# Moving the second tile's input RMS norm (square pass, root, inversion) within the start-up schedule of the ScalarE and VectorE programs

A Trainium2 kernel in raw Bass, reviewed for correctness before it was run.

## The reference

~~~python
import jax, jax.numpy as jnp
from jax import lax
import numpy as np
D_MODEL = 1024
BATCH = 1
SEQ = 1024
DEPTH = 1
DEC_BATCH = 8
DEC_SEQ = 16
PAST_LEN = 256
CHUNK = 64
HEAD_DIM = 64
ATTN_SCALE = HEAD_DIM ** -0.5
NEG_INF = -1e30
EPS = 1e-6
A_HEADS = 8
A_WIDTH = A_HEADS * HEAD_DIM
A_BACK_CHUNKS = 8
A_PAST = A_BACK_CHUNKS * CHUNK
A_BAND = (A_BACK_CHUNKS + 1) * CHUNK
REL_CLIP = 256
REL_SIZE = (CHUNK - 1) + REL_CLIP + 1
B_HEADS = 8
B_KV_HEADS = 2
B_GROUP = B_HEADS // B_KV_HEADS
B_WIDTH = B_HEADS * HEAD_DIM
B_KV_WIDTH = B_KV_HEADS * HEAD_DIM
B_WINDOW = 128
B_BACK_CHUNKS = B_WINDOW // CHUNK
B_PAST = B_BACK_CHUNKS * CHUNK
B_BAND = (B_BACK_CHUNKS + 1) * CHUNK
MIX_WIDTH = A_WIDTH + B_WIDTH
IN_WIDTH = 3 * A_WIDTH + B_WIDTH + 2 * B_KV_WIDTH
PEER_HEADS = 8
N_KEYS = 128
N_EXPERTS = N_KEYS * N_KEYS
PEER_TOPK = 16
D_KEY = 256
D_HALF = D_KEY // 2
PEER_BLOCK = 128
kernel_name = "hymba_chunk_band_swa_peer_stream_step"
def rms_norm(x, g):
    xf = x.astype(jnp.float32)
    y = xf * lax.rsqrt(jnp.mean(xf * xf, axis=-1, keepdims=True) + EPS)
    return (y * g.astype(jnp.float32)).astype(x.dtype)
def project(hn, w_in):
    z = hn @ w_in
    cuts = [A_WIDTH, 2 * A_WIDTH, 3 * A_WIDTH, 3 * A_WIDTH + B_WIDTH,
            3 * A_WIDTH + B_WIDTH + B_KV_WIDTH]
    qa, ka, va, qb, kb, vb = jnp.split(z, cuts, axis=-1)
    lead = hn.shape[:-1]
    return (qa.reshape(*lead, A_HEADS, HEAD_DIM),
            ka.reshape(*lead, A_HEADS, HEAD_DIM),
            va.reshape(*lead, A_HEADS, HEAD_DIM),
            qb.reshape(*lead, B_KV_HEADS, B_GROUP, HEAD_DIM),
            kb.reshape(*lead, B_KV_HEADS, HEAD_DIM),
            vb.reshape(*lead, B_KV_HEADS, HEAD_DIM))
def chunk_band(t, n_back):
    b, s = t.shape[:2]
    nc = s // CHUNK
    pad = [(0, 0), (n_back * CHUNK, 0)] + [(0, 0)] * (t.ndim - 2)
    tc = jnp.pad(t, pad).reshape(b, nc + n_back, CHUNK, *t.shape[2:])
    return jnp.concatenate([tc[:, j:j + nc] for j in range(n_back + 1)], axis=2)
def band_valid(nc, n_back):
    kc = jnp.arange(nc)[:, None] - n_back + jnp.arange((n_back + 1) * CHUNK)[None, :] // CHUNK
    return kc >= 0
def band_mask(qpos, kpos, n_back):
    qc = qpos[:, None] // CHUNK
    kc = kpos[None, :] // CHUNK
    return (kc <= qc) & (kc >= qc - n_back)
def rel_pos_bias(rel_bias, dist):
    idx = jnp.clip(dist, -(CHUNK - 1), REL_CLIP) + (CHUNK - 1)
    return rel_bias[:, idx].astype(jnp.float32)
def alibi_bias(dist):
    slopes = 2.0 ** (-(8.0 / B_HEADS) * jnp.arange(1, B_HEADS + 1, dtype=jnp.float32))
    return -slopes[:, None, None] * jnp.abs(dist).astype(jnp.float32)[None]
def sink_softmax(scores, sinks):
    s = sinks.astype(jnp.float32)[:, None, None]
    m = jnp.maximum(jnp.max(scores, axis=-1, keepdims=True), s)
    e = jnp.exp(scores - m)
    return e / (jnp.sum(e, axis=-1, keepdims=True) + jnp.exp(s - m))
def sample_positions(t, l):
    qpos = PAST_LEN + jnp.arange(t)
    kpos = jnp.concatenate([PAST_LEN - l + jnp.arange(l), qpos])
    return qpos, kpos
def attn_a_prompt(q, k, v, rel_bias):
    b, s = q.shape[:2]
    nc = s // CHUNK
    qc = q.reshape(b, nc, CHUNK, A_HEADS, HEAD_DIM)
    kband = chunk_band(k, A_BACK_CHUNKS)
    vband = chunk_band(v, A_BACK_CHUNKS)
    sc = jnp.einsum('bcqhd,bckhd->bchqk', qc, kband,
                    preferred_element_type=jnp.float32) * ATTN_SCALE
    dist = A_PAST + jnp.arange(CHUNK)[:, None] - jnp.arange(A_BAND)[None, :]
    sc = sc + rel_pos_bias(rel_bias, dist)
    valid = band_valid(nc, A_BACK_CHUNKS)
    sc = jnp.where(valid[None, :, None, None, :], sc, NEG_INF)
    p = jax.nn.softmax(sc, axis=-1).astype(v.dtype)
    o = jnp.einsum('bchqk,bckhd->bcqhd', p, vband)
    return o.reshape(b, s, A_WIDTH)
def attn_b_prompt(q, k, v, sinks):
    b, s = q.shape[:2]
    nc = s // CHUNK
    qc = q.reshape(b, nc, CHUNK, B_KV_HEADS, B_GROUP, HEAD_DIM)
    kband = chunk_band(k, B_BACK_CHUNKS)
    vband = chunk_band(v, B_BACK_CHUNKS)
    sc = jnp.einsum('bcqngd,bcsnd->bcngqs', qc, kband,
                    preferred_element_type=jnp.float32) * ATTN_SCALE
    sc = sc.reshape(b, nc, B_HEADS, CHUNK, B_BAND)
    dist = B_PAST + jnp.arange(CHUNK)[:, None] - jnp.arange(B_BAND)[None, :]
    sc = sc + alibi_bias(dist)
    valid = band_valid(nc, B_BACK_CHUNKS)
    sc = jnp.where(valid[None, :, None, None, :], sc, NEG_INF)
    p = sink_softmax(sc, sinks).reshape(b, nc, B_KV_HEADS, B_GROUP, CHUNK, B_BAND)
    o = jnp.einsum('bcngqs,bcsnd->bcqngd', p.astype(v.dtype), vband)
    return o.reshape(b, s, B_WIDTH)
def attn_a_sample(q, k, v, ck, cv, rel_bias):
    b, t = q.shape[:2]
    l = ck.shape[1]
    kk = jnp.concatenate([ck.astype(k.dtype), k], axis=1)
    vv = jnp.concatenate([cv.astype(v.dtype), v], axis=1)
    qpos, kpos = sample_positions(t, l)
    dist = qpos[:, None] - kpos[None, :]
    sc = jnp.einsum('bqhd,bkhd->bhqk', q, kk,
                    preferred_element_type=jnp.float32) * ATTN_SCALE
    sc = sc + rel_pos_bias(rel_bias, dist)[None]
    sc = jnp.where(band_mask(qpos, kpos, A_BACK_CHUNKS)[None, None], sc, NEG_INF)
    p = jax.nn.softmax(sc, axis=-1).astype(v.dtype)
    o = jnp.einsum('bhqk,bkhd->bqhd', p, vv)
    return o.reshape(b, t, A_WIDTH)
def attn_b_sample(q, k, v, ck, cv, sinks):
    b, t = q.shape[:2]
    l = ck.shape[1]
    kk = jnp.concatenate([ck.astype(k.dtype), k], axis=1)
    vv = jnp.concatenate([cv.astype(v.dtype), v], axis=1)
    qpos, kpos = sample_positions(t, l)
    dist = qpos[:, None] - kpos[None, :]
    sc = jnp.einsum('bqngd,bsnd->bngqs', q, kk,
                    preferred_element_type=jnp.float32) * ATTN_SCALE
    sc = sc.reshape(b, B_HEADS, t, l + t) + alibi_bias(dist)[None]
    sc = jnp.where(band_mask(qpos, kpos, B_BACK_CHUNKS)[None, None], sc, NEG_INF)
    p = sink_softmax(sc, sinks).reshape(b, B_KV_HEADS, B_GROUP, t, l + t)
    o = jnp.einsum('bngqs,bsnd->bqngd', p.astype(v.dtype), vv)
    return o.reshape(b, t, B_WIDTH)
def merge_heads(oa, ob, ga, gb, w_out):
    return jnp.concatenate([rms_norm(oa, ga), rms_norm(ob, gb)], axis=-1) @ w_out
def peer_ffn(xn, w_query, sub_keys, expert_u, expert_v):
    shape = xn.shape
    xt = xn.reshape(-1, D_MODEL)
    n = xt.shape[0]
    nb = -(-n // PEER_BLOCK)
    xt = jnp.pad(xt, ((0, nb * PEER_BLOCK - n), (0, 0))).reshape(nb, PEER_BLOCK, D_MODEL)
    def block(xb):
        q = (xb @ w_query).reshape(PEER_BLOCK, PEER_HEADS, 2, D_HALF)
        s = jnp.einsum('thpd,hpkd->thpk', q, sub_keys,
                       preferred_element_type=jnp.float32)
        sv, si = lax.top_k(s, PEER_TOPK)
        cand = sv[:, :, 0, :, None] + sv[:, :, 1, None, :]
        cidx = si[:, :, 0, :, None] * N_KEYS + si[:, :, 1, None, :]
        cand = cand.reshape(PEER_BLOCK, PEER_HEADS, PEER_TOPK * PEER_TOPK)
        cidx = cidx.reshape(PEER_BLOCK, PEER_HEADS, PEER_TOPK * PEER_TOPK)
        fv, fi = lax.top_k(cand, PEER_TOPK)
        eidx = jnp.take_along_axis(cidx, fi, axis=-1)
        g = jax.nn.softmax(fv, axis=-1)
        u = expert_u[eidx]
        a = jnp.einsum('thkd,td->thk', u, xb, preferred_element_type=jnp.float32)
        w = (g * jax.nn.gelu(a, approximate=False)).astype(xb.dtype)
        return jnp.einsum('thk,thkd->td', w, expert_v[eidx])
    out = lax.map(block, xt).reshape(nb * PEER_BLOCK, D_MODEL)[:n]
    return out.reshape(shape)
def setup_inputs(seed: int = 0) -> dict:
    key = jax.random.key(seed)
    ks = jax.random.split(key, 20)
    f32 = jnp.float32
    la = min(A_PAST, PAST_LEN)
    lb = min(B_WINDOW, PAST_LEN)
    def nrm(k, shape, scale):
        return jax.random.normal(k, shape, f32) * scale
    return {
        "x_prompt": nrm(ks[0], (BATCH, SEQ, D_MODEL), 1.0),
        "x_sample": nrm(ks[1], (DEC_BATCH, DEC_SEQ, D_MODEL), 1.0),
        "cache_a_k": nrm(ks[2], (DEPTH, DEC_BATCH, la, A_HEADS, HEAD_DIM), 1.0),
        "cache_a_v": nrm(ks[3], (DEPTH, DEC_BATCH, la, A_HEADS, HEAD_DIM), 1.0),
        "cache_b_k": nrm(ks[4], (DEPTH, DEC_BATCH, lb, B_KV_HEADS, HEAD_DIM), 1.0),
        "cache_b_v": nrm(ks[5], (DEPTH, DEC_BATCH, lb, B_KV_HEADS, HEAD_DIM), 1.0),
        "norm1_g": 1.0 + nrm(ks[6], (DEPTH, D_MODEL), 0.02),
        "w_in": nrm(ks[7], (DEPTH, D_MODEL, IN_WIDTH), D_MODEL ** -0.5),
        "rel_bias": nrm(ks[8], (DEPTH, A_HEADS, REL_SIZE), 0.1),
        "sinks": nrm(ks[9], (DEPTH, B_HEADS), 0.5),
        "out_norm_a_g": 1.0 + nrm(ks[10], (DEPTH, A_WIDTH), 0.02),
        "out_norm_b_g": 1.0 + nrm(ks[11], (DEPTH, B_WIDTH), 0.02),
        "w_out": nrm(ks[12], (DEPTH, MIX_WIDTH, D_MODEL), MIX_WIDTH ** -0.5),
        "norm2_g": 1.0 + nrm(ks[13], (DEPTH, D_MODEL), 0.02),
        "w_query": nrm(ks[14], (DEPTH, D_MODEL, PEER_HEADS * D_KEY), D_MODEL ** -0.5),
        "sub_keys": nrm(ks[15], (DEPTH, PEER_HEADS, 2, N_KEYS, D_HALF), D_HALF ** -0.5),
        "expert_u": nrm(ks[16], (DEPTH, N_EXPERTS, D_MODEL), D_MODEL ** -0.5),
        "expert_v": nrm(ks[17], (DEPTH, N_EXPERTS, D_MODEL), PEER_HEADS ** -0.5),
        "norm_f_g": 1.0 + nrm(ks[18], (D_MODEL,), 0.02),
    }
def reference(x_prompt, x_sample, cache_a_k, cache_a_v, cache_b_k, cache_b_v,
              norm1_g, w_in, rel_bias, sinks, out_norm_a_g, out_norm_b_g, w_out,
              norm2_g, w_query, sub_keys, expert_u, expert_v, norm_f_g):
    hp = x_prompt
    hs = x_sample
    la_p = min(A_PAST, x_prompt.shape[1])
    lb_p = min(B_WINDOW, x_prompt.shape[1])
    ak_p, av_p, bk_p, bv_p = [], [], [], []
    ak_s, av_s, bk_s, bv_s = [], [], [], []
    for l in range(DEPTH):
        qa, ka, va, qb, kb, vb = project(rms_norm(hp, norm1_g[l]), w_in[l])
        oa = attn_a_prompt(qa, ka, va, rel_bias[l])
        ob = attn_b_prompt(qb, kb, vb, sinks[l])
        hp = hp + merge_heads(oa, ob, out_norm_a_g[l], out_norm_b_g[l], w_out[l])
        hp = hp + peer_ffn(rms_norm(hp, norm2_g[l]), w_query[l], sub_keys[l],
                           expert_u[l], expert_v[l])
        ak_p.append(ka[:, -la_p:])
        av_p.append(va[:, -la_p:])
        bk_p.append(kb[:, -lb_p:])
        bv_p.append(vb[:, -lb_p:])
        qa, ka, va, qb, kb, vb = project(rms_norm(hs, norm1_g[l]), w_in[l])
        oa = attn_a_sample(qa, ka, va, cache_a_k[l], cache_a_v[l], rel_bias[l])
        ob = attn_b_sample(qb, kb, vb, cache_b_k[l], cache_b_v[l], sinks[l])
        hs = hs + merge_heads(oa, ob, out_norm_a_g[l], out_norm_b_g[l], w_out[l])
        hs = hs + peer_ffn(rms_norm(hs, norm2_g[l]), w_query[l], sub_keys[l],
                           expert_u[l], expert_v[l])
        ak_s.append(ka)
        av_s.append(va)
        bk_s.append(kb)
        bv_s.append(vb)
    y_prompt = rms_norm(hp, norm_f_g)
    y_sample = rms_norm(hs, norm_f_g)
    return (y_prompt, y_sample,
            jnp.stack(ak_p), jnp.stack(av_p), jnp.stack(bk_p), jnp.stack(bv_p),
            jnp.stack(ak_s), jnp.stack(av_s), jnp.stack(bk_s), jnp.stack(bv_s))
_drawn_inputs = setup_inputs
def setup_inputs(seed=0):
    import zlib
    import numpy as np
    out = dict(_drawn_inputs(seed))
    spreads = {}
    factors = {'out_norm_a_g': 9.629, 'out_norm_b_g': 9.61, 'norm2_g': 8.95, 'norm_f_g': 8.414}
    for name, (base, spread) in spreads.items():
        noise = np.random.default_rng([zlib.crc32(name.encode()), seed]).standard_normal(out[name].shape)
        drawn = base * np.exp(spread * noise) if base else spread * noise
        out[name] = __import__('jax').numpy.asarray(drawn.astype(out[name].dtype))
    for name, factor in factors.items():
        out[name] = (out[name] * factor).astype(out[name].dtype)
    return out
~~~

## The kernel before

This version passed the check below.

Parts that the change does not touch are left out, as marked.

~~~python
import concourse.bass as bass
from concourse import mybir
from concourse.alu_op_type import AluOpType as ALU
from contextlib import ExitStack
F32 = mybir.dt.float32
U32 = mybir.dt.uint32
BF16 = mybir.dt.bfloat16
ACT = mybir.ActivationFunctionType
AX_X = mybir.AxisListType.X
P = 128
D = 1024
KD = D // P
HD = 64
H = 8
AW = H * HD
NT_PROMPT = 8
NT = 9
W_IN = 3 * AW + AW + 4 * HD
A_BLK = 5
A_KEYS = A_BLK * P
B_KEYS = 2 * P
STREAMS = 8
FR = 16
CA = 256
CB = 128
EPS = 1e-6
SCALE = HD ** -0.5
NEG = -1e30
LOWEST = -3.0e38
NKEYS = 128
TOPK = 16
ROWS = [TOPK // (i + 1) for i in range(TOPK)]
CAND = sum(ROWS)
SLOTS = H * TOPK
RING = 10
FIRST_BLOCK = 4
QSP = 2
FOURS = SLOTS // 4
COLLECT_AT, SQUARES_AT, FINISH_AT = 0, 4, 5
STEP_LENGTH = {"halves": 4, "sums": 6, "best": 3, "experts": 6}
SELECTION = []
# ... lines 42 to 64 left out
PE_AT, ACT_AT, DVE_AT = {}, {}, {}
# ... lines 66 to 69 left out
PE_AT[True][1] = [("x2T",)]
ACT_AT[True][0], ACT_AT[True][2] = [("norm",)], [("x2T",)]
DVE_AT[True][0], DVE_AT[True][1] = [("norm",)], [("split_high",), ("split_low",)]
PE_EARLY = {30: [("x2T",)], 31: [("q", 0, 0)]}
ACT_EARLY = {29: [("norm",)], 31: [("x2T",)]}
DVE_EARLY = {29: [("norm",)]}
FIRST_SHARE = (20, 26, 26, 10, 10, 10, 10, 48)
FIRST_LEAD = (0, 6, 6, 6, 6, 6, 6, 0)
FIRST_AT = {b: ([], []) for b in range(8)}
# ... lines 79 to 84 left out
ARENA = 56000
V_RING, VB_RING = 6, 3
Z_IN = 3 * AW + P
BLOCKS = (0, 1, 3, 4, 2)
PIECES = range(5)
FILL = ((2, 4), (2, 4), (4, 2), (2, 4), (2, 2), (2, 2), (2, 2), (2, 2))
FILL_SAMPLE = ((2, 6), (2, 6), (2, 6), (2, 6), (2, 6), (0, 0), (0, 0), (0, 0))
# ... lines 92 to 97 left out
OUT_ORDER = ((1, 0, 2), (1, 1, 3), (0, 0, 6), (0, 1, 7))
OUT_ORDER_SAMPLE = ((1, 0, 0), (1, 1, 1), (0, 0, 6), (0, 1, 7))
S_A, S_B = slice(0, CA + FR), slice(CA + 2 * FR, CA + 3 * FR + CB)
S_KEYS = S_B.stop
# ... lines 102 to 130 left out
def build(nc, ins, outs):
# ... lines 132 to 134 left out
    h_dram = nc.dram_tensor("h_scratch", (NT * P, D), F32, kind="Internal").ap()
    ctx = ExitStack()
    with ctx:
        def sem(name):
            return ctx.enter_context(nc.semaphore(name))
        PS = ctx.enter_context(nc.psum_tensor("PS", [P, 8, 512], F32))
        ident_t = ctx.enter_context(nc.sbuf_tensor("ident", [P, P], F32))
        ident = ident_t[:, :]
        eps = ctx.enter_context(nc.sbuf_tensor("eps", [P, 1], F32))[:, :]
        arena_t = ctx.enter_context(nc.sbuf_tensor("arena", [P, ARENA], F32))
# ... lines 145 to 162 left out
        RING_AT = shared_top
# ... lines 164 to 179 left out
        STATE_AT = top[0]
# ... lines 181 to 204 left out
        EARLY_AT = top[0]
        v_0, vb_0, vb_1 = carve(AW), carve(P), carve(P)
        top[0] += 3
        ROWS_AT = top[0]
# ... lines 209 to 216 left out
        PT, OA, OB, OB_SAMPLE, SSQ, UNIT = 4, 6, 2, 7, 5, 7
        Q_FIRST, K_FIRST = 2, 3
# ... lines 219 to 337 left out
        ACC, Q_BANK, K_BANK = 0, 6, 7
# ... lines 339 to 376 left out
        with nc.Block() as block:
# ... lines 378 to 455 left out
                sp.wait_ge(kv_stored, 16 * 14)
                load_new_values(0)
                load_keys(1)
                load_cached_values(1)
                load_new_values(1)
                load_query_weights(2)
                load_query_weights(3)
                store_h(NT_PROMPT - 1)
                for b in range(2, STREAMS + 2):
                    if b < STREAMS:
                        sp.wait_ge(ds_psum, b - 1)
                        load_keys(b)
                    if b >= 4:
                        sp.wait_ge(do_psum, b - 3)
                        load_cached_values(b - 2)
                        load_new_values(b - 2)
                store_h(NT_PROMPT)
                for t in range(1, 3):
                    sp.dma_start(hb[t], h_dram[t * P:(t + 1) * P, :]).then_inc(h_in[t], 16)
                sp.dma_start(gf_bc, gf[0:1, :].broadcast_to([P, D])).then_inc(gf_in, 16)
                for t in range(NT):
                    if t >= 1:
                        store(t - 1)
                        if t + 2 < NT:
                            sp.wait_ge(y_stored, 16 * t)
                            sp.dma_start(hb[(t + 2) % 3], h_dram[(t + 2) * P:(t + 3) * P, :])\
                              .then_inc(h_in[(t + 2) % 3], 16)
                store(NT - 1)
                sp.wait_ge(y_stored, 16 * NT)
            @block.gpsimd
            def _(pool):
                ch = Chain(pool, pool_chain)
                ch.mark(pool.memset(ident, 0.0))
                ch.settle()
                pool.memset(eps, EPS).then_inc(ident_ready, 1)
                pool.wait_ge(ident_ready, 1)
                pool.affine_select(out=ident, in_=ident, compare_op=ALU.not_equal, fill=1.0, base=0,
                                   pattern=[[-1, P]], channel_multiplier=1).then_inc(ident_ready, 1)
                pool.wait_ge(ident_ready, 2)
                def gain(t):
                    if t == 0:
                        pool.wait_ge(g1_in, 16)
                    pool.wait_ge(xT_loaded, 16 * (t + 1))
                    pool.tensor_tensor(xT, xT, g1_sb.unsqueeze(2).broadcast_to([P, KD, P]), ALU.mult).then_inc(xT_ready, 1)
                gain(0)
                pool.memset(ones, 1.0).then_inc(masks, 1)
                pool.wait_ge(masks, 1)
                pool.memset(qT[:, KD * P:KD * P + FR], 0.0).then_inc(masks, 1)
                pool.wait_ge(masks, 2)
                pool.wait_ge(const_in, 16 * 5)
                pool.memset(bias_a_sb[0:64, :, A_KEYS - 64:A_KEYS], NEG).then_inc(masks, 1)
                pool.wait_ge(masks, 3)
                pool.memset(bias_a_sb[64:P, :, 0:64], NEG).then_inc(masks, 1)
                pool.wait_ge(masks, 4)
                for t in range(1, NT):
                    gain(t)
                pool.wait_ge(kv_stored, 16 * 14)
                pool.wait_ge(wo_psum, 4 * NT_PROMPT)
                pool.iota(rank, pattern=[[1, CAND]], base=0, channel_multiplier=0,
                          allow_small_or_imprecise_dtypes=True).then_inc(rank_ready, 1)
                pool.wait_ge(rank_ready, 1)
                ch.mark(pool.memset(pick, 0.0))
                ch.settle()
                for i, z in enumerate(wz):
                    pool.memset(z, 0.0).then_inc(zeros_ready, 1)
                    pool.wait_ge(zeros_ready, i + 1)
                pool.affine_select(out=pick, in_=pick, compare_op=ALU.not_equal, fill=1.0, base=0,
                                   pattern=[[-1, P]], channel_multiplier=1).then_inc(pick_ready, 1)
                pool.wait_ge(pick_ready, 1)
                for t in range(NT):
                    pool.wait_ge(routed, t + 1)
                    for o in range(SLOTS):
                        n = t * SLOTS + o
                        tok = 32 * (o % 4) + o // 4
                        r = n % RING
                        if n == 0:
                            pool.wait_ge(do_psum, STREAMS)
                            pool.wait_ge(ssq_psum, NT)
                        if n == RING - FIRST_BLOCK:
                            pool.wait_ge(wo_psum, 4 * NT)
                        if n >= RING and (n - RING) % 4 == 0:
                            pool.wait_ge(four_used, (n - RING) // 4 + 1)
                        pool.indirect_dma_start(
                            out=uv[r], out_offset=None, in_=experts,
                            in_offset=bass.IndirectOffsetOnAxis(ap=expert_T[t % 2][:, tok:tok + 1], axis=0))\
                            .then_inc(uv_in[r], 16)
            @block.scalar
            def _(act):
                def norm(t):
                    act.wait_ge(x_in[t % 3], 16 * (t // 3) + 16)
                    if t >= 2:
                        act.wait_ge(ssq_psum, t - 1)
                    act.activation(xn_flat, x_sb[t % 3], ACT.Square, accum_out=ss[:, 0:1]).then_inc(ss_ready, 1)
                    act.wait_ge(ss_ready, t + 1)
                    act.activation(rstd[:, 0:1], ss[:, 0:1], ACT.Sqrt, bias=eps, scale=1.0 / D).then_inc(rms_ready, 1)
                def piece(t, k):
                    c, scale, bank = BLOCKS[k], rstd[:, 0:1], unit(t, k)
                    act.wait_ge(proj_psum, 5 * t + k + 1)
                    if k == 0:
                        act.wait_ge(rstd_ready, t + 1)
                    if c == 1 and t >= 5:
                        act.wait_ge(kv_stored, 32 * (t - 4) if t < NT_PROMPT else 16 * 10)
                    if c in (2, 4) and t >= 2:
                        act.wait_ge(o_psum, 8 * (t - 1))
                    if c == 2:
                        act.activation(v_ring[t % V_RING], PS[:, bank, :], ACT.Copy, scale=scale).then_inc(z_ready, 1)
                    elif c == 4:
                        act.activation(vb_ring[t % VB_RING], PS[:, bank, P:2 * P], ACT.Copy, scale=scale)
                        act.activation(z[:, 3 * AW:Z_IN], PS[:, bank, 0:P], ACT.Copy, scale=scale).then_inc(z_ready, 1)
                    else:
                        at = {0: 0, 1: AW, 3: 2 * AW}[c]
                        act.activation(z[:, at:at + AW], PS[:, bank, :], ACT.Copy, scale=scale).then_inc(z_ready, 1)
                def queries(t):
                    for i, (bank, half) in enumerate(((0, 0), (PT, 1))):
                        act.wait_ge(qkT_psum, 4 * t + 2 * i + 1)
                        act.mul(qT[:, 4 * P * half:4 * P * (half + 1)], PS[:, bank, :], SCALE).then_inc(qT_ready, 1)
                def exps(t, m):
                    w = width(t, m)
                    for h in range(2):
                        c = 2 * m + h
                        act.wait_ge(nm_ready, 8 * t + m + 1)
                        act.activation(sc[2 * (m % 2) + h][:, 0:w], sc[2 * (m % 2) + h][:, 0:w], ACT.Exp,
                                       bias=nm[:, c:c + 1], accum_out=den[:, c:c + 1]).then_inc(e_ready, 1)
                    if m >= 4:
                        act.wait_ge(sd_ready, 4 * t + m - 3)
                        act.activation(es[:, 2 * m - 8:2 * m - 6], sd[:, 2 * m - 8:2 * m - 6], ACT.Exp).then_inc(es_ready, 1)
                def evacuate(t, m):
                    w = min(width(t, m), 4 * P)
                    for h in range(2):
                        act.wait_ge(pT_psum, 16 * t + 2 * m + h + 1)
                        act.wait_ge(o_psum, 8 * t + m)
                        act.copy(pT[:, h, 0:w // P, :].rearrange("p a b -> p (a b)"), PS[:, PT + h, 0:w]).then_inc(pT_ready, 1)
                def evacuate_own(t, m):
                    act.wait_ge(own_psum, owns(8 * t + m))
                    act.copy(pT[:, :, A_BLK - 1, :], PS[:, PT, 0:2 * P].rearrange("p (a b) -> p a b", a=2))\
                       .then_inc(own_ready, 1)
                def output(t, g, bank):
                    if t < NT_PROMPT:
                        act.wait_ge(o_psum, 8 * t + 4 + 4 * g)
                    else:
                        act.wait_ge(do_psum, STREAMS)
                    if t:
                        act.wait_ge(wo_psum, 4 * t)
                    half = slice(4 * g, 4 * g + 4)
                    act.copy(oT[:, half, :].rearrange("p a b -> p (a b)"), PS[:, bank, :]).then_inc(oT_ready, 1)
                    act.wait_ge(oT_ready, 2 * t + g + 1)
                    squares_of = xn if t < NT_PROMPT else sq_s
                    act.activation(squares_of[:, half, :], oT[:, half, :], ACT.Square).then_inc(sq_ready, 1)
                def out_rms(t):
                    act.wait_ge(sso_ready, t + 1)
                    act.activation(rstd[:, 1:3], ss[:, 1:3], ACT.Sqrt, bias=eps, scale=1.0 / AW).then_inc(rmso_ready, 1)
                def stream(b):
                    for r in range(2):
                        s = sc_s[2 * (b % 2) + r]
                        for g, cols in enumerate((S_A, S_B)):
                            c = 4 * (b % 2) + 2 * g + r
                            act.wait_ge(dnm_ready, b + 1)
                            act.activation(s[:, cols], s[:, cols], ACT.Exp, bias=nm[:, c:c + 1],
                                           accum_out=den[:, c:c + 1]).then_inc(de_ready, 1)
                    p = 2 * (b % 2)
                    act.wait_ge(dsd_ready, b + 1)
                    act.activation(es[:, p:p + 2], sd[:, p:p + 2], ACT.Exp).then_inc(des_ready, 1)
                def stream_turned(b):
                    for r in range(2):
                        act.wait_ge(dpT_psum, 2 * b + r + 1)
                        if b:
                            act.wait_ge(do_psum, b)
                        act.copy(pT[:, r, 0:3, :].rearrange("p a b -> p (a b)"), PS[:, PT + r, 0:3 * P]).then_inc(dpT_ready, 1)
                        act.copy(pT[0:48, r, 3, :], PS[0:48, PT + r, 3 * P:4 * P]).then_inc(dpT_ready, 1)
                def stream_normalise(b):
                    q = b % 2
                    act.wait_ge(drcp_ready, b + 1)
                    for r in range(2):
                        for g, cols in enumerate((S_A, S_B)):
                            w, c = sc_s[2 * q + r][:, cols], 4 * q + 2 * g + r
                            act.activation(w, w, ACT.Copy, scale=rcp[:, c:c + 1]).then_inc(dp_ready, 1)
                def route(t, step, k=0):
                    p = t % 2
                    queries_in, keys_in = (Q_FIRST, K_FIRST) if t == 0 else (Q_BANK, K_BANK)
                    if step == "norm":
                        act.wait_ge(h_in[t % 3], 16 * (t // 3) + 16)
                        act.activation(x2 if t else x2T_flat, hb[t % 3], ACT.Square, accum_out=ss2[:, 0:1]).then_inc(ss2_ready, 1)
                        act.wait_ge(ss2_ready, t + 1)
                        act.activation(rstd2[:, 0:1], ss2[:, 0:1], ACT.Sqrt, bias=eps, scale=1.0 / D)\
                           .then_inc(rms2_ready, 1)
                    if step == "x2T":
                        act.wait_ge(x2T_psum, t + 1)
                        act.copy(x2T_flat, flat(PT if t == 0 else Q_BANK)).then_inc(x2T_ready, 1)
                    if step == "q":
                        act.wait_ge(q_psum, 4 * t + k + 1)
                        act.copy(qT2.rearrange("p a b -> p (a b)"), PS[:, queries_in, :]).then_inc(q_ready, 1)
                    if step == "keys":
                        act.wait_ge(key_psum, 4 * t + k + 1)
                        if t == 0 and k == 0:
                            act.wait_ge(h_stored, 16 * NT_PROMPT)
                        if 4 * t + k >= 2:
                            act.wait_ge(halves_done, 4 * t + k - 1)
                        at = 4 * (k % 2)
                        act.copy(s_sb[:, at:at + 4, :].rearrange("p a b -> p (a b)"), PS[:, keys_in, :])\
                           .then_inc(key_ready, 1)
                    if step == "gates":
                        act.wait_ge(g_shift, t + 1)
                        act.activation(gate, gate, ACT.Exp).then_inc(g_exp, 1)
                    if step == "turned":
                        act.wait_ge(turn_psum, 2 * t + 2)
                        act.copy(gate_T[p], PS[:, keys_in, 0:P]).then_inc(gate_T_ready, 1)
                        act.wait_ge(gate_T_ready, t + 1)
                def squares(t):
                    act.wait_ge(acc_free, t + 1)
                    act.wait_ge(split_ready, 3 * min(t + 3, NT))
                    act.wait_ge(x2T_psum, min(t + 3, NT))
                    act.activation(x2, hb[t % 3], ACT.Square, accum_out=ss2[:, 1:2]).then_inc(ssf_ready, 1)
                    act.wait_ge(ssf_ready, t + 1)
                    act.activation(rstd2[:, 1:2], ss2[:, 1:2], ACT.Sqrt, bias=eps, scale=1.0 / D)\
                       .then_inc(rmsf_ready, 1)
                act.wait_ge(ident_ready, 2)
                norm(0)
                for k in PIECES:
                    piece(0, k)
                queries(0)
                norm(1)
                for t in range(NT_PROMPT):
                    exps(t, 0)
                    for m in range(8):
                        if m < 7:
                            exps(t, m + 1)
                        if m == 4:
                            output(t, 0, OA)
                        for k in ends(t, m, 0):
                            piece(t + 1, k)
                        evacuate(t, m)
                        for k in ends(t, m, 1):
                            piece(t + 1, k)
                        if has_own(t, m):
                            evacuate_own(t, m)
                    output(t, 1, OB)
                    queries(t + 1)
                    if t + 1 == NT_PROMPT:
                        route(0, "norm")
                    out_rms(t)
                    if t + 2 < NT:
                        norm(t + 2)
                route(0, "x2T")
                stream(0)
                stream_normalise(0)
                route(0, "q", 0)
                for b in range(STREAMS):
                    if b + 1 < STREAMS:
                        stream(b + 1)
                    stream_turned(b)
                    if b < 4:
                        route(0, "keys", b)
                    if b + 1 < STREAMS:
                        stream_normalise(b + 1)
                    if b < 3:
                        route(0, "q", b + 1)
                output(NT_PROMPT, 0, OA)
                output(NT_PROMPT, 1, OB_SAMPLE)
                route(0, "gates")
                out_rms(NT_PROMPT)
                route(0, "turned")
                act.wait_ge(zeros_ready, 2)
                for t in range(NT):
                    for f in range(FOURS):
                        if t + 1 < NT:
                            for step, *k in ACT_AT[t == 0].get(f, ()):
                                route(t + 1, step, *k)
                        if t + 2 < NT:
                            for step, *k in ACT_EARLY.get(f, ()):
                                route(t + 2, step, *k)
                        if t and f == SQUARES_AT:
                            squares(t - 1)
                        n = t * FOURS + f
                        act.wait_ge(dots_ready, 4 * n + 4)
                        act.activation(a_gelu[n % 2], a_dot[n % 2], ACT.Gelu).then_inc(gelu_ready, 1)
                        act.wait_ge(gelu_ready, n + 1)
                        if n >= 2:
                            act.wait_ge(four_used, n - 1)
                        for g in range(4):
                            tok = 32 * g + f
                            act.activation(wz[n % 2][:, g, 31:32], a_gelu[n % 2][:, g:g + 1], ACT.Copy,
                                           scale=gate_T[t % 2][:, tok:tok + 1]).then_inc(wgt_ready, 1)
                squares(NT - 1)
            @block.vector
            def _(dve):
                ch = Chain(dve, dve_chain)
                def norm(t):
                    dve.wait_ge(rms_ready, t + 1)
                    if t:
                        dve.wait_ge(z_ready, 5 * t)
                    invert_rms(dve, ch, rstd[:, 0:1], ss[:, 0:1], newton[:, :, 0:1], D)
                    dve.sem_inc(rstd_ready, 1)
                def keys(t):
                    slot = slice(t * P, (t + 1) * P)
                    k_to = k_all[:, :, slot] if t < NT_PROMPT else k_new
                    dve.wait_ge(qkT_psum, 4 * t + 2)
                    dve.tensor_copy(k_to, PS[:, 1, :].rearrange("p (a b) -> p a b", a=4)).then_inc(kT_ready, 1)
                    dve.wait_ge(qkT_psum, 4 * t + 4)
                    dve.tensor_copy(kb_all[:, slot] if t < NT_PROMPT else kb_new, PS[:, SSQ, 0:P]).then_inc(kT_ready, 1)
                def out_rms(t):
                    dve.wait_ge(ssq_psum, t + 1)
                    dve.tensor_copy(ss[:, 1:3], PS[:, SSQ, 2 * P:2 * P + 2]).then_inc(sso_ready, 1)
                    dve.wait_ge(rmso_ready, t + 1)
                    invert_rms(dve, ch, rstd[:, 1:3], ss[:, 1:3], newton, AW)
                def residual(t, i):
                    group, half, bank = out_place(t, i)
                    cols = slice(512 * half, 512 * half + 512)
                    dve.wait_ge(wo_psum, 4 * t + i + 1)
                    if i >= 2:
                        dve.wait_ge(h_ready, 4 * t + 2)
# ... lines 766 to 844 left out
                def route(t, step, k=0, h=0):
                    p = t % 2
                    hs = slice(QSP * k, QSP * (k + 1))
                    if step == "norm":
                        if t == 0:
                            dve.wait_ge(g2_in, 16)
# ... lines 851 to 856 left out
                    if step == "split_high":
                        dve.wait_ge(x2_ready, t + 1)
                        dve.tensor_copy(parts[p][0], x2).then_inc(split_ready, 1)
                        dve.wait_ge(split_ready, 3 * t + 1)
                        ch.mark(dve.tensor_tensor(left, x2, parts[p][0], ALU.subtract))
                    if step == "split_low":
                        ch.settle()
                        dve.tensor_copy(parts[p][1], left).then_inc(split_ready, 1)
                        dve.wait_ge(split_ready, 3 * t + 2)
                        dve.tensor_tensor(parts[p][2], left, parts[p][1], ALU.subtract).then_inc(split_ready, 1)
                    if step == "halves":
                        l = 4 * k + h
                        if h == 0:
                            dve.wait_ge(key_ready, 4 * t + k + 1)
                            ch.pass_on()
                        top16(sv[:, l, :], s_left, s_sb[:, 4 * (k % 2) + h, :], si_u[:, l, :])
                        ch.settle()
                        if h == 3:
                            dve.sem_inc(halves_done, 1)
                    if step == "sums":
                        ch.mark(dve.tensor_copy(si[:, 4 * k:4 * k + 4, :], si_u[:, 4 * k:4 * k + 4, :]))
                        ch.settle()
                        si4 = si.rearrange("p (h two) k -> p h two k", two=2)
                        sv4 = sv.rearrange("p (h two) k -> p h two k", two=2)
                        ch.mark(dve.tensor_scalar(si4[:, hs, 0, :], si4[:, hs, 0, :], float(NKEYS), None, ALU.mult))
                        ch.settle()
                        at = 0
                        for i, w in enumerate(ROWS):
                            if w == 1 and i and ROWS[i - 1] == 1:
                                continue
                            m = ROWS.count(1) if w == 1 else 1
                            for dst, v4 in ((cand, sv4), (expert_of, si4)):
                                if w == 1:
                                    a = v4[:, hs, 0, i:i + m]
                                    b = v4[:, hs, 1, 0:1].broadcast_to([P, QSP, m])
                                else:
                                    a = v4[:, hs, 0, i:i + 1].broadcast_to([P, QSP, w])
                                    b = v4[:, hs, 1, 0:w]
                                ch.mark(dve.tensor_tensor(dst[:, hs, at:at + w * m], a, b, ALU.add))
                            at += w * m
                        assert at == CAND
                        ch.settle()
                    if step == "best":
                        l = QSP * k + h
                        top16(fv[:, l, :], c_left, cand[:, l, :], fi_u[:, l, :])
                        ch.settle()
                    if step == "experts":
                        l = QSP * k + h
                        ch.mark(dve.tensor_copy(fi[:, l, :], fi_u[:, l, :]))
                        ch.settle()
                        ch.mark(dve.tensor_tensor(onehot, rank.unsqueeze(1).broadcast_to([P, TOPK, CAND]),
                                                  fi[:, l, :].unsqueeze(2).broadcast_to([P, TOPK, CAND]), ALU.is_equal))
                        ch.settle()
                        ch.mark(dve.tensor_tensor(onehot, onehot,
                                                  expert_of[:, l, :].unsqueeze(1).broadcast_to([P, TOPK, CAND]), ALU.mult))
                        ch.settle()
                        dve.tensor_reduce(eidx[:, TOPK * l:TOPK * (l + 1)], onehot, AX_X, ALU.add)\
                           .then_inc(eidx_ready, 1)
                        dve.wait_ge(eidx_ready, H * t + l + 1)
                    if step == "shift":
                        dve.tensor_tensor(gate.rearrange("p (h k) -> p h k", h=H), fv,
                                          fv[:, :, 0:1].broadcast_to([P, H, TOPK]), ALU.subtract).then_inc(g_shift, 1)
                    if step == "gates":
                        g3 = gate.rearrange("p (h k) -> p h k", h=H)
                        dve.wait_ge(g_exp, t + 1)
                        ch.mark(dve.tensor_reduce(gden, g3, AX_X, ALU.add))
                        ch.settle()
                        ch.mark(dve.reciprocal(gden, gden))
                        ch.settle()
                        dve.tensor_tensor(g3, g3, gden.unsqueeze(2).broadcast_to([P, H, TOPK]), ALU.mult)\
                           .then_inc(gate_ready, 1)
                        ch.restart()
                    if step == "turned":
                        dve.wait_ge(turn_psum, 2 * t + 1)
                        dve.tensor_copy(expert_T[p], PS[:, Q_FIRST if t == 0 else Q_BANK, 0:P]).then_inc(routed, 1)
                def collect(t):
                    dve.wait_ge(four_used, FOURS * (t + 1))
                    dve.tensor_tensor(hb[t % 3], PS[:, ACC:ACC + 2, :].rearrange("p a b -> p (a b)"), hb[t % 3], ALU.add)\
                       .then_inc(acc_free, 1)
                def finish(t):
                    dve.wait_ge(rmsf_ready, t + 1)
                    if t == 0:
                        dve.wait_ge(gf_in, 16)
                    invert_rms(dve, ch, rstd2[:, 1:2], ss2[:, 1:2], newton2, D)
                    ch.restart()
                    dve.scalar_tensor_tensor(out=hb[t % 3], in0=hb[t % 3], scalar=rstd2[:, 1:2], in1=gf_bc,
                                             op0=ALU.mult, op1=ALU.mult).then_inc(y_ready, 1)
                norm(0)
                keys(0)
                norm(1)
                dve.wait_ge(const_in, 16 * 5)
                dve.wait_ge(masks, 4)
                for t in range(NT_PROMPT):
                    if t:
                        residual(t - 1, 2)
                    reduce(t, 0)
                    if t:
                        residual(t - 1, 3)
                    for m in range(8):
                        normalise(t, m)
                        if m < 7:
                            reduce(t, m + 1)
                        if t == 0 and m == 3:
                            dve.wait_ge(w_out_in, 16)
                            for k in range(KD):
                                dve.tensor_scalar(w_out_sb[:, k, :], w_out_sb[:, k, :], g_ab_sb[:, k:k + 1], None, ALU.mult)\
                                   .then_inc(gw_ready, 1)
                    keys(t + 1)
                    out_rms(t)
                    if t + 1 == NT_PROMPT:
                        route(0, "norm")
                    residual(t, 0)
                    residual(t, 1)
                    if t + 2 < NT:
                        norm(t + 2)
                    ch.restart()
                residual(NT_PROMPT - 1, 2)
                dve.wait_ge(bias_s_in, 16)
                stream(0)
                residual(NT_PROMPT - 1, 3)
                stream_reciprocals(0)
                route(0, "split_high")
                route(0, "split_low")
                dve.wait_ge(rank_ready, 1)
                for b in range(STREAMS):
                    if b + 1 < STREAMS:
                        stream(b + 1)
                    for step, *k in FIRST_AT[b][0]:
                        route(0, step, *k)
                    if b + 1 < STREAMS:
                        stream_reciprocals(b + 1)
                    for step, *k in FIRST_AT[b][1]:
                        route(0, step, *k)
                route(0, "shift")
                out_rms(NT_PROMPT)
                route(0, "turned")
                route(0, "gates")
                for i in range(4):
                    residual(NT_PROMPT, i)
                for t in range(NT):
                    for f in range(FOURS):
                        n = t * FOURS + f
                        for i in range(4):
                            dot(t, 4 * f + i)
                            if t and f == COLLECT_AT and i == 1:
                                collect(t - 1)
                            if t and f == FINISH_AT and i == 0:
                                finish(t - 1)
                        if t + 1 < NT:
                            for step, *k in DVE_AT[t == 0].get(f, ()):
                                route(t + 1, step, *k)
                        if t + 2 < NT:
                            for step, *k in DVE_EARLY.get(f, ()):
                                route(t + 2, step, *k)
                collect(NT - 1)
                finish(NT - 1)
            @block.tensor
            def _(pe):
                def tr(bank, k, src):
                    return pe.transpose(PS[:, bank, k * P:(k + 1) * P], src, ident)
                def project(t, k, j):
                    c = BLOCKS[k]
                    if t == 0:
                        if j % 4 == 0:
                            pe.wait_ge(w_in_in[c][j // 4], 16)
                    if j == 0:
                        if k:
                            if t or k >= 2:
                                pe.wait_ge(z_ready, 5 * t + k if t else k - 1)
                        else:
                            pe.wait_ge(xT_ready, t + 1)
                            if t >= 2:
                                pe.wait_ge(h_ready, 4 * (t - 1))
                                pe.wait_ge(z_ready, 5 * t)
                    w = min(512, W_IN - 512 * c)
                    mm = pe.matmul(PS[:, unit(t, k), 0:w], xT[:, j, :], w_in_sb[:, j, 512 * c:512 * c + w],
                                   start=(j == 0), stop=(j == KD - 1))
                    if j == KD - 1:
                        mm.then_inc(proj_psum, 1)
                def turn_qk(t):
                    pe.wait_ge(z_ready, 5 * t + 4)
                    if t:
                        pe.wait_ge(s_read, 16 * t)
                        pe.wait_ge(pT_ready, 16 * t)
                    for bank, z0 in ((0, 0), (1, AW), (PT, 2 * AW)):
                        for k in range(4):
# ... lines 1043 to 1325 left out
def kernel(x_prompt, x_sample, cache_a_k, cache_a_v, cache_b_k, cache_b_v, norm1_g, w_in, rel_bias, sinks,
# ... lines 1327 to 1380 left out
    for name, a in arrays.items():
        a = np.ascontiguousarray(a)
        sent[f"in_{name}"] = a
        ins.append(nc.dram_tensor(f"in_{name}", a.shape, mb.dt.from_np(a.dtype), kind="ExternalInput").ap())
    shapes = [(1024, 1024), (128, 1024), (512, 512), (512, 512), (128, 128), (128, 128),
              (128, 512), (128, 512), (128, 128), (128, 128)]
    outs = [nc.dram_tensor(f"out_{i}", s, mb.dt.float32, kind="ExternalOutput").ap() for i, s in enumerate(shapes)]
# ... lines 1388 to 1393 left out
~~~

## The change

Before the first attention tile, ScalarE sits idle while it waits for the last projection block of tile 0. The change splits `norm(t)` into `norm_squares` and `norm_root`, and runs tile 1's square pass in that gap. The root stays after `queries(0)`, because `rstd` still scales the last block of tile 0. On VectorE the inversion for tile 1 moves behind `reduce(0, 0)`, so that the first score reduction, and with it the first exponentials, no longer waits for it.

~~~diff
--- before.py
+++ after.py
@@ -541,12 +541,16 @@
                             .then_inc(uv_in[r], 16)
             @block.scalar
             def _(act):
                 def norm(t):
+                    norm_squares(t)
+                    norm_root(t)
+                def norm_squares(t):
                     act.wait_ge(x_in[t % 3], 16 * (t // 3) + 16)
                     if t >= 2:
                         act.wait_ge(ssq_psum, t - 1)
                     act.activation(xn_flat, x_sb[t % 3], ACT.Square, accum_out=ss[:, 0:1]).then_inc(ss_ready, 1)
+                def norm_root(t):
                     act.wait_ge(ss_ready, t + 1)
                     act.activation(rstd[:, 0:1], ss[:, 0:1], ACT.Sqrt, bias=eps, scale=1.0 / D).then_inc(rms_ready, 1)
                 def piece(t, k):
                     c, scale, bank = BLOCKS[k], rstd[:, 0:1], unit(t, k)
@@ -671,10 +675,12 @@
                 act.wait_ge(ident_ready, 2)
                 norm(0)
                 for k in PIECES:
                     piece(0, k)
+                    if k == 3:
+                        norm_squares(1)
                 queries(0)
-                norm(1)
+                norm_root(1)
                 for t in range(NT_PROMPT):
                     exps(t, 0)
                     for m in range(8):
                         if m < 7:
@@ -942,15 +948,16 @@
                     dve.scalar_tensor_tensor(out=hb[t % 3], in0=hb[t % 3], scalar=rstd2[:, 1:2], in1=gf_bc,
                                              op0=ALU.mult, op1=ALU.mult).then_inc(y_ready, 1)
                 norm(0)
                 keys(0)
-                norm(1)
                 dve.wait_ge(const_in, 16 * 5)
                 dve.wait_ge(masks, 4)
                 for t in range(NT_PROMPT):
                     if t:
                         residual(t - 1, 2)
                     reduce(t, 0)
+                    if t == 0:
+                        norm(1)
                     if t:
                         residual(t - 1, 3)
                     for m in range(8):
                         normalise(t, m)
~~~

## The check

The check is the build for the chip, then a run in the instruction-level simulator with its race detector on. The run must end, and the outputs must be finite and agree with the reference within bounds. The ways it can end:

A. it passes
B. a data race: two accesses to the same memory (SBUF, PSUM or DRAM) that nothing orders, a PSUM bank conflict among them
C. a semaphore race: a wait that different increments can meet, or an increment or clear that is not ordered with a wait and can change what the wait sees
D. deadlock or hang: instructions wait on each other for ever, whether the build finds the cycle, the simulator stops, or the run times out
E. NaN or inf turns up in an output or on the way
F. wrong values: finite, but they differ from the reference by more than the check allows
G. a read of memory that was never written or still holds another tile's data, or an access out of bounds
H. the build refuses the kernel: no space, an operand or instruction that the hardware rules do not allow, or a check of the builder such as low-precision accumulation
I. the chip stops the program with an error

## The review, before the run

**`ss[:, 0:1]`.** `norm_squares(1)` overwrites the sum that VectorE's `norm(0)` reads in `invert_rms`. ScalarE has already passed `act.wait_ge(rstd_ready, t + 1)` in `piece(0, 0)`. VectorE raises that semaphore after its inversion, so the overwrite is ordered. The next overwrite is `norm(2)` at the end of trip 0. It follows `piece(1, 0)`, which waits for `rstd_ready` 2, so VectorE's later read is covered.

**`xn_flat`.** The earlier writer is `norm(0)`, and its completion was waited on through `ss_ready` 1. No output squares exist yet. `output(0, 0)` writes `xn` only after `norm_root(1)` has waited for `ss_ready` 2. Safe.

**`x_sb[1]`.** The wait `x_in[1] >= 16` now stands before `piece(0, 4)`. It would hang only if SP's load of that slot depended on `z_ready` 5 or something later. SP's early code is not shown.
- A wait on `proj_psum` 5 is harmless, because `project(0, 4)` needs only `z_ready` 3.
- A wait on `qkT_psum` is harmless too, because `turn_qk(0)` needs `z_ready` 4, which `piece(0, 3)` delivers.
- With three slots, the first load into slot 1 has no previous reader to wait for.

**`rstd[:, 0:1]`.** This place deserves the least trust.
- `piece(0, 4)` reads it as the scale, and `norm_root(1)` writes it after `queries(0)`.
- Formerly the `ss_ready` 2 wait came from a Square issued after `piece(0, 4)`. Now that Square precedes `piece(0, 4)`, so the wait no longer proves the read finished.
- What remains is ScalarE's program order: an earlier read, two `act.mul`, then a later write on a strict FIFO engine. The hazard the Trainium skill's VectorE page reports between unsynchronised same-engine instructions is read-after-write, which this is not.
- The kernel already relies on in-order completion: the `vb_ring` activation carries no increment of its own.
- VectorE's in-place write still waits for `rms_ready` 2 and `z_ready` 5. ScalarE's next reader, `piece(1, 0)`, waits for `rstd_ready` 2.

**VectorE order.** `reduce(0, 0)` used to inherit "ScalarE is past `queries(0)`" from `rms_ready` 2.
- The scores it reads need `qT` from `queries(0)`, which follows `piece(0, 4)` in ScalarE's order. That should cover `z` and the projection banks.
- Whether it may now overlap the second half of `queries(0)`, which reads bank `PT` = 4, is not shown. The steady loop already reduces scores while `evacuate` reads `PT`, so the score banks should be elsewhere.
- `const_in` and `masks` are still waited on before the reduction.

**Cycles.** ScalarE issues `norm_root(1)` before `exps(0, 0)`, so VectorE's `norm(1)` does not wait on its own later output. `FILL` starts with (2, 4) and (2, 4), so the eighth step of `project(1, 0)` falls in m = 1. `piece(1, 0)` therefore comes after `exps(0, 2)`, which needs `nm_ready` 3. VectorE reaches `reduce(0, 2)` only after `norm(1)`. `project(1, 1)` needs `z_ready` 6 only after that. No cycle appears.

**Counts.** `ss_ready`, `rms_ready` and `rstd_ready` each still rise once per tile. `norm(1)` is called exactly once on VectorE under `if t == 0`. Its chain marks stay ahead of the first loop `ch.restart()`, and `invert_rms` must be settled before `dve.sem_inc(rstd_ready, 1)`. `newton`, `ss` and `rstd` are not score buffers, so placing it between `reduce` and `normalise` should disturb neither.

**Numerics and build.** Operands, shapes, functions and constants are unchanged. The accumulator output belongs to a single activation, so splitting after it loses nothing. No new allocation or PSUM use appears.

Chances: A 76, B 12, C 3, D 5, E 1, F 1, G 1, H 1, I 0.

Forecast: A

## The result

The version failed with a data race.

~~~text
RaceCondition: Single-core race (core 0)
WRITE(arena) without proper synchronization with prior op READ(arena) which is Activation instruction #9, but this WRITE is only synchronized with Activation instructions through #8.
Prior Instruction I-4072 : ACT Activation wait:S[proj_psum]>=5 out=[dt.float32@arena_set+44037:[[56000, 128], [1, 512]]] in=[dt.float32@PS_set+3584:[[4096, 128], [1, 512]], 0, dt.float32@arena_set+43950:[[56000, 128], [1, 1]], 0] func=ActivationFunctionType.Copy  update:S[z_ready]++1
Current Instruction I-4078 : ACT Activation wait:S[ss_ready]>=2 out=[dt.float32@arena_set+43950:[[56000, 128], [1, 1]]] in=[dt.float32@arena_set+43947:[[56000, 128], [1, 1]], dt.float32@eps_set:[[1, 128], [1, 1]], 0.0009765625, 0] func=ActivationFunctionType.Sqrt  update:S[rms_ready]++1
~~~

## The repair

A later version passed the same check. Against the failing version:

~~~diff
--- before.py
+++ after.py
@@ -673,18 +673,19 @@
                     act.activation(rstd2[:, 1:2], ss2[:, 1:2], ACT.Sqrt, bias=eps, scale=1.0 / D)\
                        .then_inc(rmsf_ready, 1)
                 act.wait_ge(ident_ready, 2)
                 norm(0)
                 for k in PIECES:
                     piece(0, k)
                     if k == 3:
                         norm_squares(1)
                 queries(0)
+                act.wait_ge(z_ready, 5)
                 norm_root(1)
                 for t in range(NT_PROMPT):
                     exps(t, 0)
                     for m in range(8):
                         if m < 7:
                             exps(t, m + 1)
                         if m == 4:
                             output(t, 0, OA)
                         for k in ends(t, m, 0):
~~~

## Why

The two instructions can be identified from the message. The prior one waits for `proj_psum` 5, is an `ACT.Copy` of 512 columns and updates `z_ready`. In `piece` the wait is `5 * t + k + 1`, so this is `piece(0, 4)`, where `BLOCKS[4]` is 2 and the `v_ring` copy runs with `scale=rstd[:, 0:1]`. Its third input, one column at arena offset 43950, is that scale. The current one waits for `ss_ready` 2, is a Sqrt and writes offset 43950: it is the activation in `norm_root(1)`. The read of the scale and the write of the next root therefore meet on the same column.

The instruction numbers can be counted out on ScalarE:
- `norm(0)` issues #1 (Square) and #2 (Sqrt).
- Pieces 0, 1 and 2 of tile 0 issue #3, #4 and #5.
- Piece 3 is block 4 with two activations, #6 and #7.
- `norm_squares(1)` issues #8, which raises `ss_ready` to 2.
- `piece(0, 4)` issues #9.

The wait in `norm_root(1)`, `act.wait_ge(ss_ready, t + 1)`, is met by #8. It vouches for #8 and what precedes it, which is the message's "through #8". The reader is #9.

In the passing version the Square of tile 1 came after all five pieces and `queries(0)`. Its increment then vouched for `piece(0, 4)` as well, so one wait did two jobs. Moving the Square ahead of the last piece kept the read-after-write order on `ss` and dropped the write-after-read order on `rstd`.

No other path visible replaces it. `queries(0)` waits for `qkT_psum`, but `turn_qk(0)` begins with `pe.wait_ge(z_ready, 5 * t + 4)`, which is 4, the increment of piece 3. `project(0, 4)` waits for `z_ready` 3. The rest of `turn_qk` is left out, but the tool's "through #8" shows that nothing there ordered the Sqrt behind #9. ScalarE's own program order did not count as synchronisation for this pair.

The repair is one line before `norm_root(1)`: `act.wait_ge(z_ready, 5)`. Each piece raises `z_ready` once, so the fifth increment of tile 0 is #9's own completion. The Sqrt is now ordered after the read of `rstd`. This is a real ordering edge on the reported pair, and it leaves the early Square in its gap. ScalarE does not raise `z_ready` again before this wait, because `piece(1, 0)` comes later in its program.

The split into `norm_squares` and `norm_root`, the place of the Square and the move of `norm(1)` behind `reduce(0, 0)` on VectorE are all untouched by the repair, and the repaired version passes. The VectorE move is therefore not the fault. How much time the extra wait costs is not shown; it stands after `queries(0)`, whose instructions follow #9 in the same queue.

## On a chip

Harm on a chip looks unlikely but is not settled. The Trainium skill's PSUM page calls the ScalarE queue strict FIFO, and the code puts the two 512-column `act.mul` of `queries(0)` between the read and the write. The same-engine data hazard that the VectorE page measures is read-after-write, and nothing shown measures a later ScalarE write against an earlier read of a scale operand.

## The review in hindsight

The review found the exact place, called it the one deserving the least trust and stated the cause: "Now that Square precedes `piece(0, 4)`, so the wait no longer proves the read finished." It still chose A and gave B a chance of 12.

The step that went wrong is to accept as enough "What remains is ScalarE's program order: an earlier read, two `act.mul`, then a later write on a strict FIFO engine." That argues about the chip, while the check is a race detector. It was assumed without checking that the detector accepts program order on one engine for a write after a read.

The supporting example does not carry over. The `vb_ring` activation has no increment, but the next activation's increment, which is later, vouches for it through a wait. Here the awaited increment, #8, is earlier than the reader, #9. The two copies in that piece also write different memory, so they have no hazard between them.

The code held hints, though those named here are not a write after a read. GpSimd raises and waits for `masks` even between memsets of different buffers, and ScalarE waits for its own `ss_ready` and `oT_ready` before it reads what it has just written. Listing which `ScalarE` semaphore value covers #9 before the Sqrt would have given none: `ss_ready` 2 stops at #8, and the printed part of `turn_qk(0)` needs only `z_ready` 4.

## What to carry to other kernels

When an instruction that raises a semaphore is moved earlier, list every hazard that its wait covered, beyond the data it names: on that engine the wait vouches at most for what was issued up to that instruction. Check single-engine write-after-read pairs too, scale and bias columns included, because this race detector did not accept program order for such a pair on ScalarE. If an instruction has slipped behind the increment, wait on that instruction's own completion semaphore before its operand is overwritten.
